# A change to a kernel

A Trainium2 kernel in raw Bass. Each change is traced through the code before it is run; then its result is given, and at the end why.

## The inputs

From the reference program:

~~~python
D_MODEL = 1024
BATCH = 1
SEQ = 256
DEPTH = 1
GRID_W = 64
CTX_LEN = 256
NA_HEADS = 8
NA_HEAD_DIM = 64
NA_WIDTH = NA_HEADS * NA_HEAD_DIM
NA_KH = 8
NA_KW = 16
DN_HEADS = 8
DN_DK = 64
DN_DV = 64
DN_QK_W = DN_HEADS * DN_DK
DN_WIDTH = DN_HEADS * DN_DV
DN_CONV_W = 2 * DN_QK_W + DN_WIDTH
DN_CHUNK = 64
CONV_K = 3
ROPE_BASE = 10000.0
EPS = 1e-6
PROJ_WIDTH = 4 * NA_WIDTH + DN_CONV_W + DN_WIDTH + 4 * DN_HEADS + 2 * D_MODEL
DEPTH_2 = 2
CHUNK = 64
SGU_GROUPS = 4
SGU_GROUP_DIM = 64
SGU_WIDTH = SGU_GROUPS * SGU_GROUP_DIM
SGU_BLOCK = 128
RET_HEADS = 4
RET_KDIM = 64
RET_VDIM = 64
POOL_WINDOWS = (2, 4, 8, 16)
POOL_GROUP_DIM = 64
POOL_WIDTH = 4 * POOL_GROUP_DIM
MLA_HEADS = 4
MLA_Q_RANK = 256
MLA_KV_RANK = 128
MLA_NOPE_DIM = 64
MLA_ROPE_DIM = 32
MLA_V_DIM = 64
Q_BLOCK = 128
N_BRANCH = 4
BRANCH_WIDTH = 256
D_FF = 2816
PLE_DIM = 256
ALPHA = (2 * DEPTH_2) ** 0.25
BETA = (8 * DEPTH_2) ** -0.25
LN_EPS = 1e-5
RMS_EPS = 1e-6
GN_EPS = 1e-5
IN_COLS = sum(IN_SIZES)
def setup_inputs(seed=0):
    out = dict(first_inputs(seed))
    for name, value in second_inputs(seed + 1).items():
        if name != "x":
            out[name + "_2"] = value
    return out
def setup_inputs(seed=0):
    import zlib
    import numpy as np
    out = dict(_drawn_inputs(seed))
    spreads = {}
    factors = {'ctx': 4.095,
     'mod_b': 8.0,
     'norm_w': 8.0,
     'na_q_norm': 8.0,
     'na_k_norm': 8.0,
     'na_rpb': 8.0,
     'dn_A_log': 2.939,
     'dn_norm_w': 8.0,
     'sgu_ln_g_2': 8.0,
     'sgu_ln_b_2': 8.0,
     'sgu_b_2': 3.332,
     'pool_scale_2': 5.162,
     'mla_q_norm_2': 8.0,
     'mla_kv_norm_2': 8.0}
    for name, (base, spread) in spreads.items():
        noise = np.random.default_rng([zlib.crc32(name.encode()), seed]).standard_normal(out[name].shape)
        drawn = base * np.exp(spread * noise) if base else spread * noise
        out[name] = jnp.asarray(drawn.astype(out[name].dtype))
    for name, factor in factors.items():
        out[name] = (out[name] * factor).astype(out[name].dtype)
    return out
~~~

## The kernel

This version passes the check below. Parts that the changes do not touch are left out, as marked.

~~~python
import concourse.bass as bass
from concourse import mybir
from contextlib import ExitStack
import numpy as np
P = 128
T = 256
D = 1024
KD = D // P
LAYERS = 2
FF = 2816
FK = FF // P
FB = FF // 256
H1, HD = 8, 64
RING = 4
SLOT = 4 * 512
ALPHA = (2 * LAYERS) ** 0.25
NEG = -1e30
CONST = {}
_at = 0
for _name, _width in [("ident", P), ("ones", P), ("upper_incl", P), ("lower_incl", P), ("upper", P), ("lower", P),
                      ("inv_freq", 48)]:
    CONST[_name] = (_at, _width)
    _at += _width
CONST_COMMON = _at
# ... lines 25 to 27 left out
CONST_FIRST = _at
# ... lines 29 to 33 left out
CONST_COLS = _at
# ... lines 35 to 38 left out
    PAR1[_name] = (_at, _width)
    _at += _width
PAR1_COLS = _at
PAR2 = {}
_at = 0
for _name, _width in [("sgu_g", 256), ("sgu_b", 256), ("pool_scale", 256), ("q_norm", 256), ("kv_norm", 128),
                      ("sgu_bias", 4), ("pool_w", 256), ("sgu_w", 512), ("w_uq", 768), ("w_ukv", 512), ("pT", 512)]:
    PAR2[_name] = (_at, _width)
    _at += _width
PAR2_COLS = _at
SLOTS_1 = 12 + 24 + 1 + 2 + 2 + 4
SLOTS_L = 2 * FB + FB + 25 + 4 + 4 + 5 + 3 * FB
HALVES = 2
SPLIT_FFN = 3 * FB
SPLIT_SLOTS = []
for _layer in range(LAYERS):
    _at = SLOTS_1 + _layer * SLOTS_L
    for _first, _count in ((0, SPLIT_FFN), (SPLIT_FFN + 33, 4), (SPLIT_FFN + 38, SPLIT_FFN)):
        SPLIT_SLOTS += range(_at + _first, _at + _first + _count)
SPLIT_L = len(SPLIT_SLOTS) // LAYERS
def build(nc, stream, const, const_2, par1, par2, ln_params, rpb_bands, x_in, ctx_in, positions, out):
# ... lines 60 to 62 left out
    ALU = mybir.AluOpType
    ACT = mybir.ActivationFunctionType
    AX = mybir.AxisListType.X
    ctx = ExitStack()
    with ctx:
        def sb(name, cols, dt=f32):
            return ctx.enter_context(nc.sbuf_tensor(name, [P, cols], dt))
        sems = {}
        def S(name):
            if name not in sems:
                sems[name] = ctx.enter_context(nc.semaphore(name))
            return sems[name]
# ... lines 75 to 81 left out
        psum = ctx.enter_context(nc.psum_tensor("psum", [P, 8 * 512], f32))
        def carve(at, *dims):
            n = int(np.prod(dims))
            v = arena[:, at:at + n]
            if len(dims) == 1:
                return v
            if len(dims) == 2:
                return v.rearrange("p (a b) -> p a b", b=dims[1])
            return v.rearrange("p (a b c) -> p a b c", b=dims[1], c=dims[2])
        def rounded(name, at, *dims):
            n = int(np.prod(dims))
            v = nc.alloc_sbuf_tensor_at(name, [P, n], f32r, offset=arena_at + 4 * at, align_bytes=32)
            if len(dims) == 1:
                return v[:, :]
            return v[:, :].rearrange("p (a b) -> p a b", b=dims[1])
        small_at = [0]
        def tiny(*dims):
            n = int(np.prod(dims))
            v = small[:, small_at[0]:small_at[0] + n]
            small_at[0] += n
            assert small_at[0] <= 1360
            if len(dims) == 2:
                v = v.rearrange("p (a b) -> p a b", b=dims[1])
            if len(dims) == 3:
                v = v.rearrange("p (a b c) -> p a b c", b=dims[1], c=dims[2])
            return v
        def K(name, a=0, b=None):
            at, width = CONST[name] if name in CONST else CONST_2[name]
            return cst[:, at + a:at + (width if b is None else b)]
        def P1(name, a=0, b=None):
            at, width = PAR1[name]
            return pr1[:, at + a:at + (width if b is None else b)]
        ident = K("ident")
        xtok = carve(0, 2, D)
# ... lines 116 to 127 left out
        Z = 24576
# ... lines 129 to 134 left out
        U = [Z, Z + 8192]
# ... lines 136 to 147 left out
        bias = carve(Z, 2, 8, 256)
# ... lines 149 to 151 left out
        pT = carve(Z + 8192, 2, 512)
# ... lines 153 to 182 left out
        xT = carve(2048, KD, T)
        xT_hi = rounded("xT_hi", 2048, KD, T)
        xT_lo = rounded("xT_lo", 33024, KD, T)
# ... lines 186 to 191 left out
        lnp = carve(11776, 6, D)
        pr2 = carve(17920, PAR2_COLS)
# ... lines 194 to 197 left out
        V = 4096
# ... lines 199 to 201 left out
        RP = carve(V + 2048, 4, 384)
# ... lines 203 to 210 left out
        mpT = carve(V + 1024, 2, 384)
        merged = carve(38464, 2, D)
        ple = carve(21760, 2, D)
        ytmp = carve(21760 + 8192 - 0, 2, 512)
        rot = carve(V + 3584, 2, 512)
        half_out = carve(9728, 2, D)
        gtmp = carve(V + 4608, 256)
        dtmp = dntok[:, 2, 0:512]
        cs2 = tiny(2, 2, 48)
        posf = tiny(2)
        ang = tiny(2, 48)
        turns = tiny(2, 48)
        small_at[0] = 0
        css2 = tiny(2, 2)
        kpe = tiny(2, 32)
        rt4 = tiny(4, 64)
        cr = tiny(2, 2)
        st6 = tiny(2, 12)
        mv2 = tiny(2, 2)
        rst = tiny(2, 2)
# ... lines 231 to 235 left out
        def changing(x, d, lev):
            v = x.rearrange("p h (g x s) -> p h g x s", x=2, s=2 ** lev)
            return v[:, :, :, d, :]
# ... lines 239 to 242 left out
        def bank(b):
            return psum[:, b * 512:(b + 1) * 512]
        def take(eng, name):
            b, use = groups[name]
            eng.wait_ge(full[b], use + 1)
            return bank(b), empty[b]
        def moved(eng, name):
            b, use = groups[name]
            eng.wait_ge(empty[b], use + 1)
        def summed(eng, name):
            b, use = groups[name]
            eng.wait_ge(full[b], use + 1)
        block = ctx.enter_context(nc.Block())
        @block.tensor
        def _(pe):
            state = {"slot": 0, "owed": 0, "split": 0}
            def open_bank(name):
                n = len(groups)
                b, use = n % 8, n // 8
                groups[name] = (b, use)
                if use:
                    pe.wait_ge(empty[b], use)
                return bank(b), full[b]
            def owe(ins, sem=None):
                if sem is not None:
                    ins.then_inc(sem, 1)
                elif state["owed"]:
                    ins.then_inc(S("slots_used"), state["owed"])
                    state["owed"] = 0
            def mm(o, lhsT, rhs, first=True, last=True, sem=None):
                owe(nc.tensor.matmul(o, lhsT, rhs, start=first, stop=last), sem)
            def tr(o, i, sem=None):
                owe(nc.tensor.transpose(o, i, ident), sem)
            def weights():
                s = state["slot"]
                pe.wait_ge(S(f"slot{s % RING}_loaded"), 16 * (s // RING + 1))
                state["slot"] += 1
                return ring[:, (s % RING) * SLOT:(s % RING + 1) * SLOT]
            def chunks(n, width=512, keep=False):
                per = SLOT // width if width == 512 else n
                held = []
                def chunk(k):
                    while len(held) <= k // per:
                        if held and not keep:
                            state["owed"] += 1
                        held.append(weights())
                    return held[k // per][:, (k % per) * width:(k % per + 1) * width]
                def done():
                    state["owed"] += len(held) if keep else 1
                return chunk, done
            def gemm(name, lhs, tiles, nk, width=512, source=None):
                w, done = source or chunks(nk, width)
                outs = [open_bank((name, t)) for t in tiles]
                for k in range(nk):
                    for t, (o, sem) in zip(tiles, outs):
                        mm(o[:, 0:width], lhs[:, k, t * P:(t + 1) * P], w(k), k == 0, k == nk - 1,
                           sem if k == nk - 1 else None)
                if source is None:
                    done()
            def split_chunks():
                held = []
                def chunk(k):
                    if len(held) <= k // 4:
                        state["owed"] += bool(held)
                        held.append(state["split"])
                        assert SPLIT_SLOTS[state["split"]] == state["slot"]
                        state["slot"] += 1
                        state["split"] += 1
                        held_half[0] = 0
                    j = held[k // 4]
                    if held_half[0] <= k % 4 // 2:
                        held_half[0] = k % 4 // 2 + 1
                        pe.wait_ge(S("w_lo_done"), 2 * j + held_half[0])
                    at = slice(k % 4 * 512, (k % 4 + 1) * 512)
                    return w_hi[:, j % HALVES, at], w_lo[:, j % HALVES, at]
                held_half = [0]
                def done():
                    state["owed"] += 1
                return chunk, done
            def split_gemm(name, hi, lo, tiles, nk, source=None, base=0):
                w, done = source or split_chunks()
                outs = [open_bank((name, t)) for t in tiles]
                for k in range(nk):
                    for t, (o, sem) in zip(tiles, outs):
                        wh, wl = w(base + k)
                        at = slice(t * P, (t + 1) * P)
                        mm(o, hi[:, k, at], wh, k == 0, False)
                        mm(o, hi[:, k, at], wl, False, False)
                        mm(o, lo[:, k, at], wh, False, k == nk - 1, sem if k == nk - 1 else None)
                if source is None:
                    done()
# ... lines 334 to 349 left out
            def dn_transpose(c):
                pe.wait_ge(S("conv_act"), c + 1)
                o, sem = open_bank(("dnt", c))
                for t in range(4):
                    tr(o[:, t * P:(t + 1) * P], cact[:, c % 2, t * P:(t + 1) * P], sem if t == 3 else None)
# ... lines 355 to 398 left out
            def two(name, n, d, body, parity=False):
                for half in range(2):
                    o, sem = open_bank((name, n, d, half))
                    for i in range(4):
                        body(2 * i + half if parity else 4 * half + i, o[:, i * P:(i + 1) * P], sem if i == 3 else None)
# ... lines 404 to 418 left out
                    def kk(h, o, sem):
                        r = slice(64 * (h % 2), 64 * (h % 2) + 64)
                        mm(o, dkT[r, h // 2, t * P:(t + 1) * P], kbT[d][r, h // 2, :], sem=sem)
# ... lines 422 to 457 left out
                        def kq(h, o, sem):
                            r = slice(64 * (h % 2), 64 * (h % 2) + 64)
                            mm(o, dkT[r, h // 2, t * P:(t + 1) * P], dqT[r, h // 2, t * P:(t + 1) * P], sem=sem)
# ... lines 461 to 507 left out
            def na_scores(i):
                t, h = divmod(i, 8)
                r = slice(64 * (h % 2), 64 * (h % 2) + 64)
                o, sem = open_bank(("nas", i))
                mm(o, naqT[r, h // 2, t * P:(t + 1) * P], nakT[r, h // 2, :], sem=sem)
# ... lines 513 to 516 left out
            for i in range(18):
# ... lines 518 to 524 left out
                if i >= 2:
# ... lines 526 to 528 left out
                    for k in range(4):
                        mm(o[:, 0:64], pT[:, (i - 2) % 2, k * P:(k + 1) * P], nav[:, k, h * 64:(h + 1) * 64],
                           k == 0, k == 3, sem if k == 3 else None)
            def to_features(name, src, ready, count=2):
                pe.wait_ge(S(ready), count)
                for q in range(4):
                    o, sem = open_bank((name, q))
                    for j in range(2):
                        for t in range(2):
                            k = 2 * q + j
                            tr(o[:, (2 * j + t) * P:(2 * j + t + 1) * P], src(t, k), sem if j and t else None)
# ... lines 540 to 559 left out
            def ffn(L, f):
                def hidden(cb):
                    for t in range(2):
                        moved(pe, ((f"up{L}{f}", cb), t))
                    o, sem = open_bank((f"hT{L}{f}", cb))
                    for j in range(2):
                        for t in range(2):
                            tr(o[:, (2 * j + t) * P:(2 * j + t + 1) * P], hh[:, cb % 2, t, j * P:(j + 1) * P],
                               sem if j and t else None)
                for cb in range(FB):
                    split_gemm((f"up{L}{f}", cb), xT_hi, xT_lo, [0, 1], KD)
                    if cb:
                        hidden(cb - 1)
                hidden(FB - 1)
                for cb in range(FB):
                    moved(pe, (f"hT{L}{f}", cb))
                source = split_chunks()
                for cb in range(2):
                    split_gemm((f"down{L}{f}", cb), hfT_hi, hfT_lo, [0, 1], FK, source, cb * FK)
                source[1]()
            for L in range(LAYERS):
                def x_features(which):
                    to_features(f"xT{L}{which}", lambda t, k: xtok[:, t, k * P:(k + 1) * P], f"x{L}{which}")
                    for q in range(4):
                        moved(pe, (f"xT{L}{which}", q))
                x_features(0)
                ffn(L, 1)
                x_features(1)
                for b in range(4):
                    gemm((f"in{L}", b), xT, [0, 1], KD)
                gemm((f"in{L}", 4), xT, [0, 1], KD, 160)
                gemm((f"g{L}", 0), xT, [0, 1], KD)
                gemm((f"g{L}", 1), xT, [0, 1], KD)
                pe.wait_ge(S(f"sgu{L}"), 2)
                pe.wait_ge(S(f"par{L}_in"), 16)
                for t in range(2):
# ... lines 596 to 639 left out
                    mm(o, cT[:, 2, t * P:(t + 1) * P], par("w_ukv"), sem=sem)
# ... lines 641 to 646 left out
                           par("pool_w")[0:64, g * 64:(g + 1) * 64], sem=sem if g == 3 else None)
# ... lines 648 to 669 left out
                def mla_scores(h):
                    o, sem = open_bank((f"ms{L}", h))
                    mm(o[:, 0:P], mqT[0:96, h, 0:P], mkT[0:96, h, 0:P])
                    mm(o[:, P:384], mqT[0:96, h, P:T], mkT[0:96, h, :], sem=sem)
                def mla_probs(h):
                    pe.wait_ge(S(f"mP{L}"), h + 1)
                    o, sem = open_bank((f"mpT{L}", h))
                    for k in range(3):
                        tr(o[:, k * P:(k + 1) * P], msc[:, h % 2, k * P:(k + 1) * P], sem if k == 2 else None)
                def mla_out(h):
                    moved(pe, (f"mpT{L}", h))
                    o, sem = open_bank((f"mo{L}", h))
                    mm(o[:, 0:64], mpT[:, h % 2, 0:P], mv[:, 0, h * 64:(h + 1) * 64])
                    mm(o[:, 64:128], mpT[:, h % 2, P:T], mv[:, 0, h * 64:(h + 1) * 64], True, False)
                    mm(o[:, 64:128], mpT[:, h % 2, T:384], mv[:, 1, h * 64:(h + 1) * 64], False, True, sem)
# ... lines 685 to 710 left out
                for q in range(4):
                    moved(pe, (f"mgT{L}", q))
                for cb in range(2):
                    gemm((f"wo{L}", cb), yT, [0, 1], KD)
                x_features(2)
                for cb in range(2):
                    split_gemm((f"pg{L}", cb), xT_hi, xT_lo, [0, 1], KD)
                source = chunks(4)
                pTv = par("pT").rearrange("p (k t) -> p k t", t=T)
                for cb in range(2):
                    gemm((f"pp{L}", cb), pTv, [0, 1], 2, source=(lambda k, c=cb: source[0](2 * c + k), None))
                source[1]()
                ffn(L, 2)
            assert state["slot"] == SLOTS_1 + LAYERS * SLOTS_L, state
        @block.sync
        def _(sp):
            sp.dma_start(pr1[:, :], par1).then_inc(S("par_first_in"), 16)
            for s in range(SLOTS_1 + LAYERS * SLOTS_L):
                if s >= RING:
                    sp.wait_ge(S("slots_used"), s - RING + 1)
                sp.dma_start(ring[:, (s % RING) * SLOT:(s % RING + 1) * SLOT], stream[s, :, :])\
                  .then_inc(S(f"slot{s % RING}_loaded"), 16)
        @block.gpsimd
        def _(pool):
            pool.dma_start(xtok, x_in.rearrange("(t p) f -> p t f", p=P)).then_inc(S("x_in"), 16)
            pool.dma_start(ctxtok, ctx_in.rearrange("(t p) f -> p t f", p=P)).then_inc(S("ctx_in"), 16)
            pool.dma_start(cst[:, 0:CONST_FIRST], const).then_inc(S("const_in"), 16)
            pool.dma_start(pos_i[:, :], positions).then_inc(S("pos_in"), 16)
            pool.wait_ge(S("const_in"), 16)
            mul = lambda o, a, b: nc.gpsimd.tensor_tensor(o, a, b, ALU.mult)
            pool.wait_ge(S("g_ready"), 1)
            pool.wait_ge(S("qk_ready"), 1)
            pool.wait_ge(S("beta"), 1)
            summed(pool, ("g1_3", 1))
            for n in range(4):
                for d in range(2):
                    t = ORDER[d][n]
                    if n:
                        summed(pool, ("Y6", n - 1, d))
                        summed(pool, ("VN", n - 1, d))
                        summed(pool, ("SU", n - 1, d))
                    mask = K("lower") if d == 0 else K("upper")
                    mul(gm[d][:, :, :], lg[:, t, d * 8:d * 8 + 8].unsqueeze(2).to_broadcast([P, 8, P]),
                        mask.unsqueeze(1).to_broadcast([P, 8, P])).then_inc(S("gm"), 1)
                    kv = dntok[:, t, 512:1024].rearrange("p (h e) -> p h e", e=64)
                    mul(Rr[d].rearrange("p (h e) -> p h e", e=64), kv,
                        beta[:, t, d * 8:d * 8 + 8].unsqueeze(2).to_broadcast([P, 8, 64])).then_inc(S("kb"), 1)
                    if n < 3:
                        if n == 0 and d == 0:
                            moved(pool, "gc")
                        mul(kdec[d].rearrange("p (h e) -> p h e", e=64), kv,
                            egc[:, t, 16 + d * 8:24 + d * 8].unsqueeze(2).to_broadcast([P, 8, 64]))\
                            .then_inc(S("kdec"), 1)
            pool.wait_ge(S("odn"), 4)
            for t in range(2):
                for r in range(2):
                    row = 2 * t + r
                    pool.dma_start(bias[64 * r:64 * r + 64, t, :, :], rpb_bands[:, :, (3 - row) * 64:(7 - row) * 64])\
                        .then_inc(S("bias_in"), 16)
            parted = [0]
            def part(upto):
                while parted[0] < upto:
                    j = parted[0]
                    s = SPLIT_SLOTS[j] % RING
                    for i in range(2):
                        pool.wait_ge(S("w_hi_done"), 2 * j + i + 1)
                        at = i * SLOT // 2, (i + 1) * SLOT // 2
                        nc.gpsimd.tensor_tensor(w_lo[:, j % HALVES, at[0]:at[1]],
                                                ring[:, s * SLOT + at[0]:s * SLOT + at[1]],
                                                w_hi[:, j % HALVES, at[0]:at[1]].bitcast(f32), ALU.subtract)\
                            .then_inc(S("w_lo_done"), 1)
                    parted[0] += 1
            for L in range(LAYERS):
                if L:
                    part(L * SPLIT_L + 1)
                    pool.wait_ge(S(f"x{L}0"), 2)
                else:
                    pool.wait_ge(S("x00"), 2)
                    pool.dma_start(cst[:, CONST_COMMON:CONST_COLS], const_2).then_inc(S("const2_in"), 16)
                pool.dma_start(lnp, ln_params[L, :].rearrange("(a b) -> a b", b=D).partition_broadcast(P))\
                    .then_inc(S(f"ln{L}_in"), 16)
                pool.dma_start(pr2, par2[L, :, :]).then_inc(S(f"par{L}_in"), 16)
                part((L + 1) * SPLIT_L)
        @block.scalar
        def _(act):
            chain = [0]
            def note(ins):
                chain[0] += 1
                ins.then_inc(S("act_chain"), 1)
            def link(ins):
                note(ins)
                act.wait_ge(S("act_chain"), chain[0])
            A = nc.scalar.activation
            def copy(o, i):
                return A(o, i, ACT.Copy)
            def by128(ps):
                return ps.rearrange("p (a b) -> p a b", b=P)
            def evacuate(name, o, view=None):
                ps, free = take(act, name)
                copy(o, ps if view is None else view(ps)).then_inc(free, 1)
            act.wait_ge(S("par_first_in"), 16)
            A(silu_c[:, :, :], P1("c").rearrange("p (k c) -> p k c", c=2), ACT.Silu).then_inc(S("silu_c"), 1)
# ... lines 813 to 817 left out
            act.wait_ge(S("eps"), 3)
            A(rs1[:, 0:4], ss1[:, 0:4], ACT.Sqrt, bias=eps6, scale=1.0 / D).then_inc(S("rs1"), 1)
            act.wait_ge(S("modv"), 1)
            for k in range(KD):
# ... lines 822 to 828 left out
            def to_tokens(c):
                evacuate(("dnt", c), dntok[:, :, c * P:(c + 1) * P], by128)
# ... lines 831 to 906 left out
            act.wait_ge(S("on"), 1)
            A(on, hn[:, 0:2, 0:8], ACT.Sqrt, bias=eps6, scale=1.0 / 64).then_inc(S("on2"), 1)
            for q in range(4):
                evacuate(("o1T", q), oT[:, 2 * q:2 * q + 2, :], lambda ps: ps.rearrange("p (a b) -> p a b", b=T))
# ... lines 911 to 916 left out
            A(cs2[:, :, 1, :], ang, ACT.Sin).then_inc(S("sincos"), 1)
            A(cs2[:, :, 0, :], turns, ACT.Sin, bias=half_pi, scale=-1.0).then_inc(S("sincos"), 1)
            def root(name, count, o, i, eps, scale=1.0):
                act.wait_ge(S(name), count)
                A(o, i, ACT.Sqrt, bias=eps, scale=scale).then_inc(S(name + "_root"), 1)
            def ffn(L, f):
                for cb in range(FB + 1):
                    if cb < FB:
                        for t in range(2):
                            if cb >= 2:
                                moved(act, ((f"up{L}{f}", cb - 2), t))
                            ps, _ = take(act, ((f"up{L}{f}", cb), t))
                            A(hs[:, cb % 2, t, :], ps[:, 0:256], ACT.Silu).then_inc(S(f"silu{L}{f}"), 1)
                    if cb:
                        ps, _ = take(act, (f"hT{L}{f}", cb - 1))
                        copy(hfT_hi[:, 2 * cb - 2:2 * cb, :], by256(ps)).then_inc(S(f"hT_hi{L}{f}"), 1)
                for cb in range(2):
                    for t in range(2):
                        ps, free = take(act, ((f"down{L}{f}", cb), t))
                        A(half_out[:, t, cb * 512:(cb + 1) * 512], ps, ACT.Copy, scale=0.5).then_inc(free, 1)
            def norm_root(L, which):
                for t in range(2):
                    root(f"var{L}{which}", t + 1, rst[:, t, 0:1], mv2[:, t, 1:2], eps5)
            for L in range(LAYERS):
                def x_features(which):
                    for q in range(4):
                        if which == 1:
                            evacuate((f"xT{L}{which}", q), xT[:, 2 * q:2 * q + 2, :], by256)
                        else:
                            ps, _ = take(act, (f"xT{L}{which}", q))
                            copy(xT_hi[:, 2 * q:2 * q + 2, :], by256(ps)).then_inc(S(f"xT_hi{L}{which}"), 1)
                x_features(0)
                ffn(L, 1)
                norm_root(L, 1)
                x_features(1)
                for t in range(2):
                    ps, free = take(act, ((f"in{L}", 0), t))
# ... lines 954 to 974 left out
                def gate(b):
                    for t in range(2):
                        ps, free = take(act, ((f"g{L}", b), t))
                        A(gates[:, t, b * 512:(b + 1) * 512], ps, ACT.Sigmoid).then_inc(free, 1)
# ... lines 979 to 982 left out
                for q in range(2):
                    ps, free = take(act, (f"pl{L}", q))
                    copy(plT[0:64, 2 * q:2 * q + 2, :], by256(ps)[0:64]).then_inc(free, 1)
                gate(2)
                for t in range(2):
# ... lines 988 to 1005 left out
                def exps(h):
                    act.wait_ge(S(f"mmx{L}"), h + 1)
                    for t, (a, b) in enumerate(((0, P), (P, 384))):
                        ins = A(msc[:, h % 2, a:b], msc[:, h % 2, a:b], ACT.Exp, bias=mmx[:, h % 2, t:t + 1],
                                accum_out=msum[:, h, t:t + 1])
                    ins.then_inc(S(f"mP{L}"), 1)
                def probs(h):
                    if h >= 2:
                        summed(act, (f"mo{L}", h - 2))
                    evacuate((f"mpT{L}", h), mpT[:, h % 2, :], lambda ps: ps[:, 0:384])
# ... lines 1016 to 1037 left out
        def _(dve):
            chain = [0]
            def note(ins):
                chain[0] += 1
                ins.then_inc(S("dve_chain"), 1)
            def link(ins):
                note(ins)
                dve.wait_ge(S("dve_chain"), chain[0])
            V_ = nc.vector
            def mul(o, a, b):
                return V_.tensor_tensor(o, a, b, ALU.mult)
            def add(o, a, b):
                return V_.tensor_tensor(o, a, b, ALU.add)
            def sub(o, a, b):
                return V_.tensor_tensor(o, a, b, ALU.subtract)
            def heads(v, e=64):
                return v.rearrange("p (h e) -> p h e", e=e)
            def wide(v, e):
                return v.unsqueeze(2).to_broadcast([v.shape[0], v.shape[1], e])
            def over(v, n):
                return v.unsqueeze(1).to_broadcast([v.shape[0], n, v.shape[1]])
# ... lines 1059 to 1159 left out
            def halves(name, n, d, body, parity=False):
                for half in range(2):
                    ps, free = take(dve, (name, n, d, half))
                    body(slice(half, 8, 2) if parity else slice(4 * half, 4 * half + 4), ps.rearrange("p (a b) -> p a b", b=P)).then_inc(free, 1)
            for n in range(4):
# ... lines 1165 to 1174 left out
                def coupling(lev, d):
                    lm = "level_f" if d == 0 else "level_b"
                    if lev > 1:
                        summed(dve, (f"Y{lev - 1}", n, d))
                    else:
                        dve.wait_ge(S("Xt0"), 2 * n + d + 1)
                    mul(gm[d], Lt[d], over(K(lm, lev * P, (lev + 1) * P), 8)).then_inc(S("Bt"), 1)
# ... lines 1182 to 1191 left out
                for d in range(2):
# ... lines 1193 to 1195 left out
                    R = heads(Rr[d])
# ... lines 1197 to 1286 left out
            for br in range(2):
                for cb in range(2):
                    for t in range(2):
# ... lines 1290 to 1294 left out
                        else:
# ... lines 1296 to 1299 left out
                            note(ins)
                            dve.wait_ge(S("dve_chain"), chain[0])
            V_.tensor_scalar(nmx, rs1[:, 0:2], 0.0, None, ALU.mult).then_inc(S("m1"), 2)
            moved(dve, ("gbc", 1))
            for cb in range(2):
# ... lines 1305 to 1317 left out
            def head(upto):
                while headed[0] < upto:
                    j = headed[0]
                    slot = SPLIT_SLOTS[j]
                    dve.wait_ge(S(f"slot{slot % RING}_loaded"), 16 * (slot // RING + 1))
                    if j >= HALVES:
                        dve.wait_ge(S("slots_used"), SPLIT_SLOTS[j - HALVES] + 1)
                    for i in range(2):
                        at = (slot % RING) * SLOT + i * SLOT // 2
                        V_.tensor_copy(w_hi[:, j % HALVES, i * SLOT // 2:(i + 1) * SLOT // 2],
                                       ring[:, at:at + SLOT // 2]).then_inc(S("w_hi_done"), 1)
                    headed[0] += 1
            def x_features(L, which):
                for q in range(4):
                    ps, free = take(dve, (f"xT{L}{which}", q))
                    dve.wait_ge(S(f"xT_hi{L}{which}"), q + 1)
                    hi = xT_hi[:, 2 * q:2 * q + 2, :]
                    sub(xT_lo[:, 2 * q:2 * q + 2, :], by256(ps), hi.bitcast(f32)).then_inc(free, 1)
            def layer_norm(L, which, nxt, ahead=0):
                g, b = lnp[:, 2 * which - 2, :], lnp[:, 2 * which - 1, :]
                for t in range(2):
                    for half in range(2):
                        link(V_.bn_stats(st6[:, t, 6 * half:6 * half + 6], xtok[:, t, half * 512:(half + 1) * 512]))
                    V_.bn_aggr(mv2[:, t, :], st6[:, t, :]).then_inc(S(f"var{L}{which}"), 1)
                head(ahead)
                for t in range(2):
                    dve.wait_ge(S(f"var{L}{which}_root"), t + 1)
                    link(V_.reciprocal(rst[:, t, 0:1], rst[:, t, 0:1]))
                    xs = xtok[:, t, :]
                    link(V_.tensor_scalar(xs, xs, mv2[:, t, 0:1], rst[:, t, 0:1], ALU.subtract, ALU.mult))
                    link(mul(xs, xs, g))
                    add(xs, xs, b).then_inc(S(nxt), 1)
                dve.wait_ge(S(nxt), 2)
            def ffn(L, f, j):
                def hidden_lo(cb):
                    ps, free = take(dve, (f"hT{L}{f}", cb))
                    dve.wait_ge(S(f"hT_hi{L}{f}"), cb + 1)
                    hi = hfT_hi[:, 2 * cb:2 * cb + 2, :]
                    sub(hfT_lo[:, 2 * cb:2 * cb + 2, :], by256(ps), hi.bitcast(f32)).then_inc(free, 1)
                for cb in range(FB):
                    head(j + 2 * cb + 4)
                    for t in range(2):
                        if cb >= 2:
                            summed(dve, (f"hT{L}{f}", cb - 2))
                        dve.wait_ge(S(f"silu{L}{f}"), 2 * cb + t + 1)
                        ps, free = take(dve, ((f"up{L}{f}", cb), t))
                        mul(hh[:, cb % 2, t, :], ps[:, 256:512], hs[:, cb % 2, t, :]).then_inc(free, 1)
                    if cb:
                        hidden_lo(cb - 1)
                hidden_lo(FB - 1)
                head(j + SPLIT_FFN)
                for cb in range(2):
                    for t in range(2):
                        moved(dve, ((f"down{L}{f}", cb), t))
                        xs = xtok[:, t, cb * 512:(cb + 1) * 512]
                        link(V_.scalar_tensor_tensor(xs, xs, ALPHA, half_out[:, t, cb * 512:(cb + 1) * 512],
                                                     ALU.mult, ALU.add))
                        if f == 2:
                            link(add(xs, xs, ple[:, t, cb * 512:(cb + 1) * 512]))
            for L in range(LAYERS):
                par = lambda name: pr2[:, PAR2[name][0]:PAR2[name][0] + PAR2[name][1]]
                head(L * SPLIT_L + 1)
                x_features(L, 0)
                head(L * SPLIT_L + 2)
                ffn(L, 1, L * SPLIT_L)
                dve.wait_ge(S(f"ln{L}_in"), 16)
                dve.wait_ge(S(f"par{L}_in"), 16)
                layer_norm(L, 1, f"x{L}1")
                note(mul(wsgu, par("sgu_w").rearrange("p (g t) -> p g t", t=P), over(K("upper_incl"), 4)))
                for t in range(2):
                    moved(dve, ((f"in{L}", 0), t))
                    link(V_.bn_stats(st6[:, t, 0:6], prj[:, t, 256:512]))
                    V_.bn_aggr(mv2[:, t, :], st6[:, t, 0:6]).then_inc(S(f"sgv{L}"), 1)
                dve.wait_ge(S("sincos"), 2)
                for t in range(2):
# ... lines 1393 to 1412 left out
                for t in range(2):
# ... lines 1414 to 1417 left out
                    V_.scalar_tensor_tensor(prj[:, t, 2048:2176], prj[:, t, 2048:2176], css2[:, t, 1:2],
                                            par("kv_norm"), ALU.mult, ALU.mult).then_inc(S(f"cn{L}"), 1)
                for t in range(2):
                    kr = prj[:, t, 2176:2208]
# ... lines 1422 to 1484 left out
                for h in range(4):
# ... lines 1486 to 1491 left out
                    ins.then_inc(free, 1)
                V_.tensor_scalar(g4, g4, 0.0, None, ALU.mult).then_inc(S(f"y{L}"), 2)
                for n in range(4):
                    for cb in range(2):
# ... lines 1496 to 1509 left out
                for cb in range(2):
                    for t in range(2):
                        ps, free = take(dve, ((f"wo{L}", cb), t))
                        xs = xtok[:, t, cb * 512:(cb + 1) * 512]
                        V_.scalar_tensor_tensor(xs, xs, ALPHA, ps, ALU.mult, ALU.add).then_inc(free, 1)
                        moved(dve, ((f"wo{L}", cb), t))
                j = L * SPLIT_L + SPLIT_FFN
                layer_norm(L, 2, f"x{L}2", j + 2)
                x_features(L, 2)
                head(j + 4 + 2)
                for cb in range(2):
                    for t in range(2):
                        moved(dve, ((f"pg{L}", cb), t))
                        ps, free = take(dve, ((f"pp{L}", cb), t))
                        s = ple[:, t, cb * 512:(cb + 1) * 512]
                        mul(s, s, ps).then_inc(free, 1)
                ffn(L, 2, j + 4)
                layer_norm(L, 3, f"x{L + 1}0", (L + 1) * SPLIT_L + 1 if L + 1 < LAYERS else 0)
        @block.sync
        def _(sp):
            sp.wait_ge(S(f"x{LAYERS}0"), 2)
            sp.dma_start(out.rearrange("(t p) f -> p t f", p=P), xtok).then_inc(S("out_done"), 16)
            sp.wait_ge(S("out_done"), 16)
ORDER = [[2, 3, 0, 1], [3, 2, 1, 0]]
DN_SCALE = 64 ** -0.5
TWO_PI = [6.28125, 0.0019350051879882812, 3.019916050561733e-07]
def stream_of(pieces):
# ... lines 1537 to 1547 left out
    return slots
def column_blocks(w, width=512):
    return [w[k:k + P, c:c + width] for c in range(0, w.shape[1], width) for k in range(0, w.shape[0], P)]
def up_blocks(w):
    return [np.concatenate([w[k:k + P, c:c + 256], w[k:k + P, FF + c:FF + c + 256]], axis=1)
            for c in range(0, FF, 256) for k in range(0, D, P)]
# ... lines 1554 to 1590 left out
    for name, (at, width) in CONST.items():
        blob[:, at:at + width] = c[name]
    blob_2 = np.zeros((P, CONST_COLS - CONST_COMMON), f)
    for name, (at, width) in CONST_2.items():
        blob_2[:, at - CONST_COMMON:at - CONST_COMMON + width] = c[name]
    return blob, blob_2
def blob_of(layout, cols, parts):
    blob = np.zeros((P, cols), np.float32)
    for name, (at, width) in layout.items():
        blob[:parts[name].shape[0], at:at + width] = parts[name]
    return blob
def chunk_rows(w):
    return w.reshape(-1, P, w.shape[1]).transpose(1, 0, 2).reshape(P, -1)
def layout(x):
# ... lines 1605 to 1612 left out
    for L in range(LAYERS):
# ... lines 1614 to 1620 left out
    col = lambda v: v.reshape(-1, P).T
# ... lines 1622 to 1626 left out
    par2 = np.stack([blob_of(PAR2, PAR2_COLS, {
        "sgu_g": rows(x["sgu_ln_g_2"][L]), "sgu_b": rows(x["sgu_ln_b_2"][L]), "pool_scale": rows(x["pool_scale_2"][L]),
        "q_norm": rows(x["mla_q_norm_2"][L]), "kv_norm": rows(x["mla_kv_norm_2"][L]), "sgu_bias": x["sgu_b_2"][L].T,
        "pool_w": x["pool_w_2"][L].transpose(1, 0, 2).reshape(64, 256),
        "sgu_w": x["sgu_w_2"][L].transpose(2, 0, 1).reshape(P, 512),
        "w_uq": chunk_rows(x["mla_w_uq_2"][L]), "w_ukv": x["mla_w_ukv_2"][L],
        "pT": chunk_rows(np.ascontiguousarray(x["p_2"][L, 0].T))}) for L in range(LAYERS)])
    ln = np.stack([np.concatenate([x[n][L] for n in ("ln1_g_2", "ln1_b_2", "ln2_g_2", "ln2_b_2", "ln3_g_2", "ln3_b_2")])
                   for L in range(LAYERS)])
    rpb = np.zeros((8, 7, 127), np.float32)
    rpb[:, :, 48:79] = x["na_rpb"][0][:, 4:11]
    bands = np.stack([rpb[:, :, 63 - cq:127 - cq].reshape(8, 7 * 64) for cq in range(64)])
    const, const_2 = constants()
    return {
# ... lines 1641 to 1644 left out
def kernel(**inputs):
    import concourse.bacc as bacc
    from concourse.bass_utils import run_bass_kernel_spmd
    arrays = {n: np.ascontiguousarray(a) for n, a in layout({k: np.asarray(v) for k, v in inputs.items()}).items()}
    nc = bacc.Bacc("TRN2", target_bir_lowering=False, num_devices=1, dynamic_dma_scratch_size=4096)
    args = {n: nc.dram_tensor(n, a.shape, mybir.dt.from_np(a.dtype), kind="ExternalInput").ap()
            for n, a in arrays.items()}
    out = nc.dram_tensor("out", (T, D), mybir.dt.float32, kind="ExternalOutput").ap()
    build(nc, out=out, **args)
    r = run_bass_kernel_spmd(nc, [arrays], core_ids=[0])
    return r.results[0]["out"].reshape(1, T, D)
~~~

## The check

Each version is built for the chip and then run in the instruction-level simulator with its race detector on. The run must end, and the outputs must be finite and agree with the reference within bounds. A version can fail by a data race, a semaphore race, a deadlock, NaN or inf, wrong values, a read of memory that it has not written, or a refusal by the build. The simulator fills memory that was never written with NaN and refuses most reads of bytes that still belong to an earlier tile.

## Change 1, to the kernel above

~~~diff
--- before.py
+++ after.py
@@ -42,10 +42,11 @@
 PAR2 = {}
 _at = 0
 for _name, _width in [("sgu_g", 256), ("sgu_b", 256), ("pool_scale", 256), ("q_norm", 256), ("kv_norm", 128),
-                      ("sgu_bias", 4), ("pool_w", 256), ("sgu_w", 512), ("w_uq", 768), ("w_ukv", 512), ("pT", 512)]:
+                      ("sgu_bias", 4), ("pool_w", 256), ("sgu_w", 512), ("w_uq", 768), ("w_ukv", 512), ("pT", 512), ("ln_T", 48)]:
     PAR2[_name] = (_at, _width)
     _at += _width
 PAR2_COLS = _at
+LN_NAMES = ("ln1_g_2", "ln1_b_2", "ln2_g_2", "ln2_b_2", "ln3_g_2", "ln3_b_2")
 SLOTS_1 = 12 + 24 + 1 + 2 + 2 + 4
 SLOTS_L = 2 * FB + FB + 25 + 4 + 4 + 5 + 3 * FB
 HALVES = 2
@@ -214,8 +215,13 @@
         ytmp = carve(21760 + 8192 - 0, 2, 512)
         rot = carve(V + 3584, 2, 512)
         half_out = carve(9728, 2, D)
+        norm_out = half_out
+        xT_sum = carve(33024, KD, T)
         gtmp = carve(V + 4608, 256)
         dtmp = dntok[:, 2, 0:512]
+        def ln_column(L, which, k):
+            at = PAR2["ln_T"][0] + 16 * ((which - 1) % 3) + k
+            return pr2[:, at:at + 1], pr2[:, at + 8:at + 9]
         cs2 = tiny(2, 2, 48)
         posf = tiny(2)
         ang = tiny(2, 48)
@@ -290,10 +296,12 @@
                 def done():
                     state["owed"] += len(held) if keep else 1
                 return chunk, done
-            def gemm(name, lhs, tiles, nk, width=512, source=None):
+            def gemm(name, lhs, tiles, nk, width=512, source=None, pairs=None):
                 w, done = source or chunks(nk, width)
                 outs = [open_bank((name, t)) for t in tiles]
                 for k in range(nk):
+                    if pairs and k % 2 == 0:
+                        moved(pe, (pairs, k // 2))
                     for t, (o, sem) in zip(tiles, outs):
                         mm(o[:, 0:width], lhs[:, k, t * P:(t + 1) * P], w(k), k == 0, k == nk - 1,
                            sem if k == nk - 1 else None)
@@ -319,10 +327,12 @@
                 def done():
                     state["owed"] += 1
                 return chunk, done
-            def split_gemm(name, hi, lo, tiles, nk, source=None, base=0):
+            def split_gemm(name, hi, lo, tiles, nk, source=None, base=0, pairs=None):
                 w, done = source or split_chunks()
                 outs = [open_bank((name, t)) for t in tiles]
                 for k in range(nk):
+                    if pairs and k % 2 == 0:
+                        moved(pe, (pairs, k // 2))
                     for t, (o, sem) in zip(tiles, outs):
                         wh, wl = w(base + k)
                         at = slice(t * P, (t + 1) * P)
@@ -567,7 +577,8 @@
                             tr(o[:, (2 * j + t) * P:(2 * j + t + 1) * P], hh[:, cb % 2, t, j * P:(j + 1) * P],
                                sem if j and t else None)
                 for cb in range(FB):
-                    split_gemm((f"up{L}{f}", cb), xT_hi, xT_lo, [0, 1], KD)
+                    split_gemm((f"up{L}{f}", cb), xT_hi, xT_lo, [0, 1], KD,
+                               pairs=f"xT{L}0" if f == 1 and cb == 0 else None)
                     if cb:
                         hidden(cb - 1)
                 hidden(FB - 1)
@@ -579,14 +590,13 @@
                 source[1]()
             for L in range(LAYERS):
                 def x_features(which):
-                    to_features(f"xT{L}{which}", lambda t, k: xtok[:, t, k * P:(k + 1) * P], f"x{L}{which}")
-                    for q in range(4):
-                        moved(pe, (f"xT{L}{which}", q))
+                    source = xtok if L == 0 and which == 0 else norm_out
+                    to_features(f"xT{L}{which}", lambda t, k: source[:, t, k * P:(k + 1) * P], f"x{L}{which}")
                 x_features(0)
                 ffn(L, 1)
                 x_features(1)
                 for b in range(4):
-                    gemm((f"in{L}", b), xT, [0, 1], KD)
+                    gemm((f"in{L}", b), xT, [0, 1], KD, pairs=None if b else f"xT{L}1")
                 gemm((f"in{L}", 4), xT, [0, 1], KD, 160)
                 gemm((f"g{L}", 0), xT, [0, 1], KD)
                 gemm((f"g{L}", 1), xT, [0, 1], KD)
@@ -714,7 +724,7 @@
                     gemm((f"wo{L}", cb), yT, [0, 1], KD)
                 x_features(2)
                 for cb in range(2):
-                    split_gemm((f"pg{L}", cb), xT_hi, xT_lo, [0, 1], KD)
+                    split_gemm((f"pg{L}", cb), xT_hi, xT_lo, [0, 1], KD, pairs=None if cb else f"xT{L}2")
                 source = chunks(4)
                 pTv = par("pT").rearrange("p (k t) -> p k t", t=T)
                 for cb in range(2):
@@ -782,8 +792,8 @@
                     parted[0] += 1
             for L in range(LAYERS):
                 if L:
-                    part(L * SPLIT_L + 1)
-                    pool.wait_ge(S(f"x{L}0"), 2)
+                    part(L * SPLIT_L + 2)
+                    pool.wait_ge(S(f"x{L}0_tok"), 2)
                 else:
                     pool.wait_ge(S("x00"), 2)
                     pool.dma_start(cst[:, CONST_COMMON:CONST_COLS], const_2).then_inc(S("const2_in"), 16)
@@ -920,6 +930,8 @@
                 act.wait_ge(S(name), count)
                 A(o, i, ACT.Sqrt, bias=eps, scale=scale).then_inc(S(name + "_root"), 1)
             def ffn(L, f):
+                if L or f == 2:
+                    act.wait_ge(S(f"x{L}{2 * f - 2}_tok"), 2)
                 for cb in range(FB + 1):
                     if cb < FB:
                         for t in range(2):
@@ -940,11 +952,16 @@
             for L in range(LAYERS):
                 def x_features(which):
                     for q in range(4):
-                        if which == 1:
-                            evacuate((f"xT{L}{which}", q), xT[:, 2 * q:2 * q + 2, :], by256)
+                        ps, free = take(act, (f"xT{L}{which}", q))
+                        dst, done = (xT, free) if which == 1 else (xT_hi, S(f"xT_hi{L}{which}"))
+                        if L == 0 and which == 0:
+                            copy(dst[:, 2 * q:2 * q + 2, :], by256(ps)).then_inc(done, 1)
                         else:
-                            ps, _ = take(act, (f"xT{L}{which}", q))
-                            copy(xT_hi[:, 2 * q:2 * q + 2, :], by256(ps)).then_inc(S(f"xT_hi{L}{which}"), 1)
+                            for i in range(2):
+                                gain, shift = ln_column(L, which, 2 * q + i)
+                                ins = A(dst[:, 2 * q + i, :], ps[:, i * T:(i + 1) * T], ACT.Identity,
+                                        bias=shift, scale=gain)
+                            ins.then_inc(done, 1)
                 x_features(0)
                 ffn(L, 1)
                 norm_root(L, 1)
@@ -1331,23 +1348,34 @@
                 for q in range(4):
                     ps, free = take(dve, (f"xT{L}{which}", q))
                     dve.wait_ge(S(f"xT_hi{L}{which}"), q + 1)
+                    value = by256(ps)
+                    if L or which:
+                        value = xT_sum[:, 2 * q:2 * q + 2, :]
+                        for i in range(2):
+                            gain, shift = ln_column(L, which, 2 * q + i)
+                            note(V_.tensor_scalar(value[:, i, :], ps[:, i * T:(i + 1) * T], gain, shift,
+                                                  ALU.mult, ALU.add))
+                        dve.wait_ge(S("dve_chain"), chain[0])
                     hi = xT_hi[:, 2 * q:2 * q + 2, :]
-                    sub(xT_lo[:, 2 * q:2 * q + 2, :], by256(ps), hi.bitcast(f32)).then_inc(free, 1)
+                    sub(xT_lo[:, 2 * q:2 * q + 2, :], value, hi.bitcast(f32)).then_inc(free, 1)
+            def stats(L, which, t, half):
+                link(V_.bn_stats(st6[:, t, 6 * half:6 * half + 6], xtok[:, t, half * 512:(half + 1) * 512]))
+                if half:
+                    V_.bn_aggr(mv2[:, t, :], st6[:, t, :]).then_inc(S(f"var{L}{which}"), 1)
             def layer_norm(L, which, nxt, ahead=0):
-                g, b = lnp[:, 2 * which - 2, :], lnp[:, 2 * which - 1, :]
-                for t in range(2):
-                    for half in range(2):
-                        link(V_.bn_stats(st6[:, t, 6 * half:6 * half + 6], xtok[:, t, half * 512:(half + 1) * 512]))
-                    V_.bn_aggr(mv2[:, t, :], st6[:, t, :]).then_inc(S(f"var{L}{which}"), 1)
                 head(ahead)
                 for t in range(2):
                     dve.wait_ge(S(f"var{L}{which}_root"), t + 1)
                     link(V_.reciprocal(rst[:, t, 0:1], rst[:, t, 0:1]))
+                    V_.tensor_scalar(norm_out[:, t, :], xtok[:, t, :], mv2[:, t, 0:1], rst[:, t, 0:1],
+                                     ALU.subtract, ALU.mult).then_inc(S(nxt), 1)
+                dve.wait_ge(S(nxt), 2)
+            def tokens(which, nxt):
+                for t in range(2):
                     xs = xtok[:, t, :]
-                    link(V_.tensor_scalar(xs, xs, mv2[:, t, 0:1], rst[:, t, 0:1], ALU.subtract, ALU.mult))
-                    link(mul(xs, xs, g))
-                    add(xs, xs, b).then_inc(S(nxt), 1)
-                dve.wait_ge(S(nxt), 2)
+                    link(mul(xs, norm_out[:, t, :], lnp[:, 2 * which - 2, :]))
+                    add(xs, xs, lnp[:, 2 * which - 1, :]).then_inc(S(nxt + "_tok"), 1)
+                dve.wait_ge(S(nxt + "_tok"), 2)
             def ffn(L, f, j):
                 def hidden_lo(cb):
                     ps, free = take(dve, (f"hT{L}{f}", cb))
@@ -1374,15 +1402,19 @@
                                                      ALU.mult, ALU.add))
                         if f == 2:
                             link(add(xs, xs, ple[:, t, cb * 512:(cb + 1) * 512]))
+                        stats(L, 2 * f - 1, t, cb)
             for L in range(LAYERS):
                 par = lambda name: pr2[:, PAR2[name][0]:PAR2[name][0] + PAR2[name][1]]
                 head(L * SPLIT_L + 1)
                 x_features(L, 0)
                 head(L * SPLIT_L + 2)
+                if L:
+                    tokens(3, f"x{L}0")
                 ffn(L, 1, L * SPLIT_L)
                 dve.wait_ge(S(f"ln{L}_in"), 16)
                 dve.wait_ge(S(f"par{L}_in"), 16)
                 layer_norm(L, 1, f"x{L}1")
+                tokens(1, f"x{L}1")
                 note(mul(wsgu, par("sgu_w").rearrange("p (g t) -> p g t", t=P), over(K("upper_incl"), 4)))
                 for t in range(2):
                     moved(dve, ((f"in{L}", 0), t))
@@ -1513,9 +1545,11 @@
                         xs = xtok[:, t, cb * 512:(cb + 1) * 512]
                         V_.scalar_tensor_tensor(xs, xs, ALPHA, ps, ALU.mult, ALU.add).then_inc(free, 1)
                         moved(dve, ((f"wo{L}", cb), t))
+                        stats(L, 2, t, cb)
                 j = L * SPLIT_L + SPLIT_FFN
                 layer_norm(L, 2, f"x{L}2", j + 2)
                 x_features(L, 2)
+                tokens(2, f"x{L}2")
                 head(j + 4 + 2)
                 for cb in range(2):
                     for t in range(2):
@@ -1525,9 +1559,10 @@
                         mul(s, s, ps).then_inc(free, 1)
                 ffn(L, 2, j + 4)
                 layer_norm(L, 3, f"x{L + 1}0", (L + 1) * SPLIT_L + 1 if L + 1 < LAYERS else 0)
+            tokens(3, f"x{LAYERS}0")
         @block.sync
         def _(sp):
-            sp.wait_ge(S(f"x{LAYERS}0"), 2)
+            sp.wait_ge(S(f"x{LAYERS}0_tok"), 2)
             sp.dma_start(out.rearrange("(t p) f -> p t f", p=P), xtok).then_inc(S("out_done"), 16)
             sp.wait_ge(S("out_done"), 16)
 ORDER = [[2, 3, 0, 1], [3, 2, 1, 0]]
@@ -1630,8 +1665,9 @@
         "pool_w": x["pool_w_2"][L].transpose(1, 0, 2).reshape(64, 256),
         "sgu_w": x["sgu_w_2"][L].transpose(2, 0, 1).reshape(P, 512),
         "w_uq": chunk_rows(x["mla_w_uq_2"][L]), "w_ukv": x["mla_w_ukv_2"][L],
-        "pT": chunk_rows(np.ascontiguousarray(x["p_2"][L, 0].T))}) for L in range(LAYERS)])
-    ln = np.stack([np.concatenate([x[n][L] for n in ("ln1_g_2", "ln1_b_2", "ln2_g_2", "ln2_b_2", "ln3_g_2", "ln3_b_2")])
+        "pT": chunk_rows(np.ascontiguousarray(x["p_2"][L, 0].T)),
+        "ln_T": np.concatenate([col(x[n][L]) for n in LN_NAMES], axis=1)}) for L in range(LAYERS)])
+    ln = np.stack([np.concatenate([x[n][L] for n in LN_NAMES])
                    for L in range(LAYERS)])
     rpb = np.zeros((8, 7, 127), np.float32)
     rpb[:, :, 48:79] = x["na_rpb"][0][:, 4:11]
~~~

### Trace

1. The diff, hunk by hunk.
- `PAR2` gains `("ln_T", 48)`, and `LN_NAMES` is added.
- `norm_out = half_out` (arena 9728, 2×1024), `xT_sum = carve(33024, KD, T)` (the columns of `xT_lo`), and `ln_column`, which returns gain and shift columns of `pr2`.
- `gemm` and `split_gemm` take `pairs`, a wait on `empty` of xT group k // 2 before even k.
- The first up, first in and first pg gemm pass `pairs`. PE's `x_features` loses its four `moved` waits and reads `norm_out`, except at L=0, which=0.
- GpSimd: `part(L * SPLIT_L + 2)`, then a wait on `x{L}0_tok`.
- ScalarE: `ffn` waits on `x..._tok`; `x_features` applies gain and shift per 256-column chunk.
- VectorE: affine into `xT_sum`; `stats` moves into the residual loops; `layer_norm` writes `norm_out`; `tokens` writes `xtok`.
- The output DMA waits on `x20_tok`. The host adds `ln_T`.

2. Space. The old widths sum to 256·4 + 128 + 4 + 256 + 512 + 768 + 512 + 512 = 3716, so `pr2` ran 17920..21636. With 48 more it ends at 21684. `ple` starts at 21760, so it still fits among the printed carves. Some carves are left out, so the gap 21636..21684 cannot be checked further.

3. Is the column index right? `col(v)` is `v.reshape(-1, P).T`, 128×8, and six of them make 48. `at = 16 * ((which - 1) % 3) + k`: which=1 gives 0 (ln1_g), +8 is ln1_b; which=2 gives 16; which=0 gives (−1)%3 = 2, so 32, ln3. Largest column is 32+7+8 = 47. Chunk k holds feature k·128+p, matching the transposed partition. The bank layout `(2j+t)*P` makes `ps[:, i*T:(i+1)*T]` chunk 2q+i over both token tiles.

4. Is `pr2` loaded, and of the right layer, at each read? For which=1 VectorE waits `par{L}_in` before `layer_norm` increments `x{L}1`; PE waits that, and ScalarE waits PE's bank, so its read is behind the DMA. For which=0 at L=1 the wanted values are ln3 of layer 0. The reload waits `x10_tok` ≥ 2, incremented by `add` in `tokens`, which stands after VectorE's `x_features(1, 0)`. That function waits `xT_hi10` at q+1 for every q, so ScalarE's four pairs are done, and VectorE's own affine reads are closed by `dve.wait_ge(S("dve_chain"), chain[0])`. `lnp` is read by `mul` (linked) and by the counted `add`. The reload therefore follows every reader.

5. ScalarE and VectorE on one bank. ScalarE issues two activations per q and only the second carries the increment. The Trainium skill's PSUM page warns that ScalarE and VectorE reading one bank × quadrant raise a collision, so the first must also be finished. The tensor-engine page calls ScalarE's queue strict FIFO, and one pipeline at one element per cycle writes 256 elements of i=0 ahead of i=1; the second's completion covers the first. VectorE's two reads are waited through the chain before `sub` frees the bank, and `sub` itself no longer reads PSUM.

6. `xT_sum` and `xT_lo` share bytes. `sub(xT_lo, value, hi)` has output and first input at identical addresses with identical shapes, so each element is read before its own write; `tensor_tensor` has no 2-port mode that would split the pattern. The writers of `value` are waited. VectorE rounds the product and sum separately while ScalarE uses one fused step, but lo is value − hi, so a one-ulp difference in hi is absorbed. The last writer of the bytes is the f32r `sub`.

7. The removed PE waits. `moved(pe, (f"xT{L}{which}", q))` for q=0..3 is replaced in the first consumer: k=0,2,4,6 wait for q=0,1,2,3. Up for f=1, cb=0 covers xT{L}0; in b=0 covers xT{L}1; pg cb=0 covers xT{L}2. Each covers all eight k, so later gemms and f=2's up need none. For which 0 and 2 `empty` comes from `sub`, after hi; for which 1 from ScalarE's second activation. The outputs open two further banks, n+4 and n+5, distinct from xT's n..n+3.

8. Does PE stall for ever in that first up? At L=1, k=0 needs `w_lo_done` for the first slot: VectorE `head(SPLIT_L + 1)` precedes `x_features`. k=4 needs the second: `head(L * SPLIT_L + 2)` follows it and waits `slots_used` for the last slot of layer 0. `source[1]()` leaves that owed, and the first `tr` of xT10, with sem None, pays it. PE issues all sixteen transposes before up, so VectorE advances. GpSimd now does two parts before `x10_tok`; `tokens` waits on no other engine. The first pg likewise: `head(j + 2)` precedes `x{L}2`, as before, and the fourth slot is reached after `tokens`. No cycle.

9. `norm_out` against `half_out`. ScalarE overwrites these bytes in down. Readers are PE's transposes, finished because ScalarE itself took all four banks, and `tokens` on VectorE. For L=1, f=1 the wait is `x10_tok`; for f=2 it is 2·2−2, `x{L}2_tok`. At L=0, f=1 nothing was normalised and the guard skips it. For which=1 the next printed write is `layer_norm` 2 on VectorE itself, after the linked `mul` and the `x{L}1_tok` wait. In the other direction, `layer_norm` writes after the linked `scalar_tensor_tensor` read `half_out`.

10. Unseen buffers in 9728..11776 during the branches would matter for which=1 and 2. `gtmp` ends at 8960 and `lnp` begins at 11776, so no printed carve meets the range; other carves are left out and are not guessed at.

11. `stats`. In `ffn` each slice is updated under `link` before `bn_stats`; in wo `moved(dve, ...)` waits for the update. Half 0 is written for both t, then at cb=1 half 1, linked, and `bn_aggr` increments var in order t=0, 1. ScalarE's `root` waits t+1. `rst` and `mv2` were last read by earlier waited instructions. `layer_norm` then reads `xtok` into `norm_out`, and `dve.wait_ge(S(nxt), 2)` precedes the overwrite by `tokens`.

12. `xtok` at other uses. PE reads it directly only for xT00, before down changes it. L=1's first residual follows `tokens(3, "x10")`; the final `tokens(3, "x20")` uses layer 1's `lnp`, and the output DMA waits `x20_tok` ≥ 2. Pointer scalars are fp32 [128,1] in SBUF, legal on both engines, and all operands start at partition 0.

13. Weighing: nothing printed fails. The riskiest new access is ScalarE's write in `ffn` into bytes `tokens` reads, closed by `act.wait_ge(S(f"x{L}{2 * f - 2}_tok"), 2)`. What remains is hidden layout at 9728 and past 21636. The forecast is a pass.

Verdict before the run: it passes the check (chance of passing: 85 in 100).

### Result

The version passed the check.

## Why change 1 passed

A near version failed with a data race:

~~~text
PsumBankConflict: PSUM bank conflict (core 0): Activation READ(psum) and the earlier DVE READ(psum) both use PSUM bank 6, partitions 0-31, and nothing orders them: the earlier instruction is DVE instruction #734 and engine Activation is only synchronized with DVE instructions through #732.
[cut]
~~~

From that version to this one:

~~~diff
--- before.py
+++ after.py
@@ -1348,4 +1348,5 @@
                 for q in range(4):
                     ps, free = take(dve, (f"xT{L}{which}", q))
+                    dve.wait_ge(S(f"xT_hi{L}{which}"), q + 1)
                     value = by256(ps)
                     if L or which:
@@ -1356,5 +1357,4 @@
                                                   ALU.mult, ALU.add))
                         dve.wait_ge(S("dve_chain"), chain[0])
-                    dve.wait_ge(S(f"xT_hi{L}{which}"), q + 1)
                     hi = xT_hi[:, 2 * q:2 * q + 2, :]
                     sub(xT_lo[:, 2 * q:2 * q + 2, :], value, hi.bitcast(f32)).then_inc(free, 1)
~~~

The tightest place is VectorE's `x_features`. In the passing kernel before this change, its only read of the transposed bank was `sub(..., by256(ps), ...)`, which stood after `dve.wait_ge(S(f"xT_hi{L}{which}"), q + 1)`. The change adds two `tensor_scalar` reads of `ps`, while ScalarE reads the same bank for `xT_hi`. Both engines pass `take` on the same `full` count, so `take` does not order them against each other.

The line that keeps this right is the `xT_hi` wait, placed directly after `take` and so ahead of the new reads. ScalarE increments that semaphore on the second of its two activations, and a Trainium skill page calls its queue strict FIFO.

The near version keeps the wait but moves it below the affine, just before `sub`. The message then reports an Activation read and an earlier DVE read of bank 6, with Activation synchronized only through DVE #732 while the read is #734. The pair is likely one of ScalarE's new activations and one of the new `tensor_scalar` reads; the message does not name the lines.

The rule comes from the message and from the skill's PSUM page: two engines on one bank and quadrant collide even when both only read.

On a chip. No chip run of this version is shown, and a pass in the simulator leaves that open.

The trace in hindsight. The forecast was right. Step 5 decided it: it saw that ScalarE and VectorE may not read one bank together and took ScalarE's second activation as covering the first. It did not quote the wait that holds VectorE back; only step 4 mentions `xT_hi10`, for another purpose, and step 13 names a different place as riskiest.

Step 5 is false in "`sub` itself no longer reads PSUM": at L=0, which=0 `value` stays `by256(ps)`, so that `sub` still reads the bank, after the wait.

Steps 2 and 10 left the hidden carves open. The pass reports no conflict on those arena bytes in the simulator.

To carry over. When a change adds PSUM reads ahead of an existing one, check that the wait for the other engine's read of that bank stands before the first new read, not only before the old one.
